# A change to a kernel

A Trainium2 kernel in raw Bass. Each change is traced through the code before it is run; then its result is given, and at the end why.

## The inputs

From the reference program:

~~~python
D_MODEL = 1024
BATCH = 1
SEQ = 256
DEPTH = 2
N_CONV_LAYERS = DEPTH // 2
N_MLA_LAYERS = DEPTH - N_CONV_LAYERS
CONV_WIDTH = 3
V_HEAD_DIM = 128
N_HEADS = D_MODEL // V_HEAD_DIM
QK_NOPE_DIM = 128
QK_ROPE_DIM = 64
KV_LORA_RANK = D_MODEL // 4
Q_LORA_RANK = 3 * D_MODEL // 8
D_FF = -(-8 * D_MODEL // (3 * 256)) * 256
ROPE_THETA = 10000.0
RMS_EPS = 1e-6
Q_BLOCK = 128
DEPTH_2 = 1
EPS = 1e-6
GRID_W = 64
D_MIX = D_MODEL
GLA_HEADS = 4
GLA_DK = 64
GLA_DV = 128
GLA_KEY_WIDTH = GLA_HEADS * GLA_DK
GLA_WIDTH = GLA_HEADS * GLA_DV
GLA_GATE_RANK = 16
GLA_GATE_NORM = 16.0
GLA_CHUNK = 64
ATT_HEADS = 8
ATT_KV_HEADS = 2
ATT_HEAD_DIM = 64
ATT_WIDTH = ATT_HEADS * ATT_HEAD_DIM
ATT_KV_WIDTH = ATT_KV_HEADS * ATT_HEAD_DIM
N_GROUPS = 8
EXPERTS_PER_GROUP = 8
N_EXPERTS = N_GROUPS * EXPERTS_PER_GROUP
TOP_K = 2
D_EXPERT = 512
MOE_BLOCK = 128
D_IN = 2336
_drawn_inputs = setup_inputs
def setup_inputs(seed=0):
    out = dict(first_inputs(seed))
    for name, value in second_inputs(seed + 1).items():
        if name != "x":
            out[name + "_2"] = value
    return out
def setup_inputs(seed=0):
    import zlib
    import numpy as np
    out = dict(_drawn_inputs(seed))
    spreads = {}
    factors = {'conv_ffn_norm_g': 3.571,
     'kv_norm_g': 6.471,
     'kv_latent_norm_g': 5.748,
     'mla_norm_g': 8.0,
     'mla_q_norm_g': 8.0,
     'mla_ffn_norm_g': 3.34,
     'gla_up_fwd_bias_2': 3.766,
     'gla_up_bwd_bias_2': 4.036,
     'gla_out_gain_2': 4.461,
     'q_norm_gain_2': 3.543,
     'k_norm_gain_2': 4.444,
     'att_out_gain_2': 4.831,
     'norm2_gain_2': 2.947,
     'b_group_2': 8.0,
     'b_expert_2': 7.219,
     'final_gain_2': 2.826}
    for name, (base, spread) in spreads.items():
        noise = np.random.default_rng([zlib.crc32(name.encode()), seed]).standard_normal(out[name].shape)
        drawn = base * np.exp(spread * noise) if base else spread * noise
        out[name] = __import__('jax').numpy.asarray(drawn.astype(out[name].dtype))
    for name, factor in factors.items():
        out[name] = (out[name] * factor).astype(out[name].dtype)
    return out
~~~

## The kernel

This version passes the check below. Parts that the changes do not touch are left out, as marked.

~~~python
import concourse.bass as bass
from concourse import mybir
import numpy as np
F32 = mybir.dt.float32
F32R = mybir.dt.float32r
I32 = mybir.dt.int32
U32 = mybir.dt.uint32
ALU = mybir.AluOpType
ACT = mybir.ActivationFunctionType
AX = mybir.AxisListType.X
P = 128
T = 256
TT = T // P
D = 1024
KD = D // P
EPS = 1e-6
# ... lines 17 to 27 left out
AH, AKV, AD = 8, 2, 64
NG, EPG = 8, 8
NE = NG * EPG
DE = 512
CAP = 32
QUAD = P // CAP
# ... lines 34 to 63 left out
for _name, _n in (("ident", 128), ("half", 2), ("iota", 64), ("before", 128), ("ones", 128), ("causal", 384),
# ... lines 65 to 70 left out
def shape_constants():
    c = np.zeros((P, NCONST), np.float32)
    def put(name, a):
        at, n = CONST[name]
        c[:, at:at + n] = a
    p = np.arange(P)
    put("ident", np.eye(P))
# ... lines 78 to 87 left out
    for tt in range(TT):
        t = tt * P + p
        row, col = (t // 64).astype(np.float32), (t % 64).astype(np.float32)
        ang = np.concatenate([row[:, None] * inv, col[:, None] * inv], axis=1).astype(np.float32)
        at = CONST["ax_cos"][0] + 32 * tt
        c[:, at:at + 32] = np.cos(ang)
        at = CONST["ax_sin"][0] + 32 * tt
# ... lines 95 to 99 left out
def program(nc, a, consts_d, out):
    sems, chained = {}, {}
    def s(name):
        name = chained.get(name, name)
        if name not in sems:
            sems[name] = nc.alloc_semaphore(name)
        return sems[name]
    stages = {}
    for kind, runs in (
            ("acc", [(t, 2) for t in ("cv", "ffn1", "mla", "ffn2", "mix")]),
            ("ssq", [("cv", 2), ("ffn1", 2), ("mla", 2), ("latq", 1), ("latkv", 1), ("ffn2", 2), ("end1", 2), ("n1", 2), ("g", 1), ("a", 1),
                     ("n2", 2), ("end", 2)]),
            ("mean", [("cv", 2), ("ffn1", 1), ("mla", 1), ("latq", 1), ("latkv", 1), ("ffn2", 1), ("end1", 1), ("n1", 1), ("qkn", 1), ("g", 1),
                      ("a", 1), ("n2", 1), ("end", 2)]),
            ("rstd", [("cv", 2), ("ffn1", 1), ("mla", 1), ("latq", 1), ("latkv", 1), ("ffn2", 1), ("end1", 1), ("n1", 1), ("qkn", 1), ("g", 1),
                      ("a", 1), ("n2", 1), ("end", 2)]),
            ("xn", [("cv", 2)]),
            ("T", [("cv", 4), ("ffn1", 4), ("mla", 4), ("ffn2", 4), ("n1", 4), ("n2", 4)]),
            ("hi", [("cvx", 4), ("ffn1x", 4), ("mlaq", 4), ("mlax", 4), ("cq", 2), ("cl", 1), ("ffn2x", 4), ("n1x", 4), ("og", 2),
                    ("mo", 2)]),
            ("lo", [("cvx", 4), ("ffn1x", 4), ("mlaq", 4), ("mlax", 4), ("cq", 2), ("cl", 1), ("ffn2x", 4), ("n1x", 4), ("og", 2),
                    ("mo", 2)]),
# ... lines 122 to 126 left out
    for sem, runs in (
            ("win_pe", [("logits", 1), ("aqT", 1), ("akT", 1), ("gscores", 1), ("kl_T", 1), ("kv", 1), ("own", 1), ("past", 1)]),
            ("win_dve", [("zt", 1), ("absx", 1), ("gqk_read", 1), ("d1d3", 1), ("qe_ke", 1), ("kl", 1), ("masked", 1), ("states", 1), ("osum", 1)]),
            ("win_act", [("qk_read", 1), ("gate_read", 1), ("softplus", 1), ("sg_read", 1), ("e", 4), ("gv_read", 1), ("klt", 1), ("past_read", 1)])):
# ... lines 131 to 134 left out
    def mark(name, n):
        sem, base = stages.get(name, (name, 0))
        return s(sem), base + n
# ... lines 138 to 147 left out
    h = sb("h", [P, TT, D])
    x_slots = sb("x_slots", [P, 4, UNIT])
    at = nc.lookup_mloc(x_slots).addr
# ... lines 151 to 155 left out
    small = sb("small", [P, 256])
    WORK = 14336
    work = sb("work", [P, WORK])
    ps = nc.alloc_psum_tensor("ps", [P, 8, 512], F32)
    def const(name):
        at, n = CONST[name]
        return cst[:, at:at + n]
    ident = const("ident")
    def col(name, i=0):
        return pcol[:, ROWS[name] + i:ROWS[name] + i + 1]
    def wk(at, n):
        assert at + n <= WORK
        return work[:, at:at + n]
    def bank(b, n=512, at=0):
        return ps[:, b, at:at + n]
    def num(u, i=None):
        return u if i is None else i * RAW + u
    def load(sp, u, unit, i=None):
        src, n = unit
        if u >= RAW:
            sp.wait_ge(s("raw_read"), num(u - RAW + 1, i))
        sp.dma_start(raw[:, u % RAW, 0:n], src).then_inc(s(f"raw_full{u % RAW}"), 16)
    def split_hi(act, u, n, i=None):
# ... lines 179 to 182 left out
        act.activation(w_split[:, u % SPLIT, 0, 0:n], raw[:, u % RAW, 0:n], ACT.Copy).then_inc(s("hi_done"), 1)
# ... lines 184 to 189 left out
        at = slice(n * half, n * half + n)
        dve.wait_ge(s("hi_done"), u + 1)
        return dve.tensor_tensor(w_split[:, u % SPLIT, 1, at], raw[:, u % RAW, at], w_split[:, u % SPLIT, 0, at].bitcast(F32), ALU.subtract)
    def first_hi(act):
        half = UNIT // 2
        act.wait_ge(s("first_half"), 16)
        act.activation(w_split[:, 0, 0, 0:half], raw[:, 0, 0:half], ACT.Copy).then_inc(s("first_hi"), 1)
        act.wait_ge(s("raw_full0"), 16)
        act.activation(w_split[:, 0, 0, half:UNIT], raw[:, 0, half:UNIT], ACT.Copy).then_inc(s("hi_done"), 1)
    def first_lo(dve):
        half = UNIT // 2
# ... lines 201 to 237 left out
        for tt in tiles:
# ... lines 239 to 256 left out
        for tt in range(TT):
# ... lines 258 to 301 left out
    SQ = (2048, 8448)
    def square(act, tag, q, tt):
# ... lines 304 to 307 left out
        act.activation(wk(SQ[tag == "n2"], D), x, ACT.Square, accum_out=small[:, tt:tt + 1]).then_inc(s("all_ssq"), 1)
    def norm_act(act, tag, after):
        for tt in range(TT):
            act.wait_ge(*after(tt))
            square(act, tag, tt, tt)
    def tile_rstd_pool(pool, tag, q, tt):
        pool.wait_ge(*mark(f"{tag}_mean", q + 1))
        pool.tensor_tensor(small[:, 4 + tt:5 + tt], small[:, 2 + tt:3 + tt], const("half")[:, 0:1], ALU.pow).then_inc(s("all_rstd"), 1)
    def norm_pool(pool, tag):
        for tt in range(TT):
            tile_rstd_pool(pool, tag, tt, tt)
    def tile_rstd_dve(dve, tag, q, tt):
        dve.wait_ge(*mark(f"{tag}_ssq", q + 1))
        dve.tensor_scalar(small[:, 2 + tt:3 + tt], small[:, tt:tt + 1], 1.0 / D, EPS, ALU.mult, ALU.add).then_inc(s("all_mean"), 1)
        dve.wait_ge(*mark(f"{tag}_rstd", q + 1))
    def normed_rows(dve, tt):
        dve.tensor_scalar(wk(XN + tt * D, D), h[:, tt, :], small[:, 4 + tt:5 + tt], None, ALU.mult).then_inc(s("all_xn"), 1)
    def norm_dve(dve, tag):
        for tt in range(TT):
# ... lines 327 to 329 left out
        for tt in range(TT):
# ... lines 331 to 349 left out
    def add_sums(dve, units_done, prev, split=None):
        for q in range(3):
# ... lines 352 to 361 left out
            dve.tensor_tensor(h[:, tt, at:at + n], h[:, tt, at:at + n], src, ALU.add).then_inc(s("all_h"), 1)
    def both_rstd_dve(dve, tag):
        dve.wait_ge(*mark(f"{tag}_ssq", 2))
        dve.tensor_scalar(small[:, 2:4], small[:, 0:2], 1.0 / D, EPS, ALU.mult, ALU.add).then_inc(s("all_mean"), 1)
        dve.wait_ge(*mark(f"{tag}_rstd", 1))
    def both_rstd_pool(pool, tag, at=4):
        pool.wait_ge(*mark(f"{tag}_mean", 1))
        pool.tensor_tensor(small[:, at:at + 2], small[:, 2:4], const("half")[:, 0:1].broadcast_to([P, 2]), ALU.pow).then_inc(s("all_rstd"), 1)
# ... lines 370 to 372 left out
        for tt in range(TT):
# ... lines 374 to 377 left out
        for tt in range(TT):
# ... lines 379 to 412 left out
    def parameter_columns(pe, part, b):
# ... lines 414 to 418 left out
        pe.transpose(bank(b, n), work[0:n, ROW_AT + P * part:ROW_AT + P * part + P], ident[0:n, 0:n]).then_inc(s("pcol_T"), 1)
# ... lines 420 to 453 left out
        last = by_token(pe, u, ACC, (aT_hi[:, j % 2], aT_lo[:, j % 2]), [0, 1], 2, D, 512, False, j == JC - 1,
                        between=first_rows(pe, "cv", "ffn1") if j == JC - 1 else None)
        last.then_inc(s("used"), 1)
    def conv_act(act):
# ... lines 458 to 463 left out
        for j in range(JC):
# ... lines 465 to 474 left out
            act.activation(wk(CV, 512), bank(conv_bank(j, 0)), ACT.Copy).then_inc(s("cv_c"), 1)
# ... lines 476 to 547 left out
        prev, after = (("cv", "mla"), ("mla", "n1"))[n - 1]
# ... lines 549 to 638 left out
    def rstd_dve(dve, tag, groups, at, n):
        for first, count, width in groups:
            last = dve.tensor_scalar(small[:, at + first - groups[0][0]:at + first - groups[0][0] + count],
                                     small[:, first:first + count], 1.0 / width, EPS, ALU.mult, ALU.add)
        last.then_inc(s("all_mean"), 1)
        dve.wait_ge(*mark(f"{tag}_rstd", 1))
    def rstd_pool(pool, tag, at, n):
        pool.wait_ge(*mark(f"{tag}_mean", 1))
        pool.tensor_tensor(small[:, at + n:at + 2 * n], small[:, at:at + n],
                           const("half")[:, 0:1].broadcast_to([P, n]), ALU.pow).then_inc(s("all_rstd"), 1)
# ... lines 649 to 654 left out
    SCALE = (NOPE + ROPE) ** -0.5
    cos_p = lambda tt: wk(ROT + 32 * tt, 32)
    sin_p = lambda tt: wk(ROT + 64 + 32 * tt, 32)
    def rope_tables_dve(dve):
# ... lines 659 to 663 left out
        for tt in range(TT):
# ... lines 665 to 675 left out
        dve.tensor_scalar(ang, ang, -1.0, float(np.pi / 2), ALU.mult, ALU.add).then_inc(s("angles"), 1)
# ... lines 677 to 782 left out
        def out_unit(q, tiles=range(TT)):
# ... lines 784 to 796 left out
        for tt in range(TT):
# ... lines 798 to 829 left out
    def mla_act(act):
# ... lines 831 to 836 left out
        def latent_squares(units, b, n, at):
# ... lines 838 to 841 left out
            last.then_inc(s("all_ssq"), 1)
# ... lines 843 to 851 left out
        def queries_read(unit, q, b):
            act.wait_ge(s("used"), unit + 1)
            act.activation(wk(QN + 512 * q, 512), bank(b), ACT.Copy).then_inc(s("qn_read"), 1)
        def keys_read(q, b):
            act.wait_ge(s("keys"), q + 1)
            act.activation(wk(KN + 1024 * q, 1024), ps[:, b:b + 2, :].rearrange("p b n -> p (b n)"), ACT.Copy).then_inc(s("kn_read"), 1)
        def rotated_read(half, b):
            act.wait_ge(s("qpe_T"), half + 1)
            act.activation(wk(QPT + 512 * half, 512), bank(b), ACT.Copy).then_inc(s("qpt"), 1)
        def head(t):
            if t < HEADS:
# ... lines 863 to 866 left out
                for tt, (c0, n) in enumerate(((0, P), (P, T))):
                    last = act.activation(wk(PB + 384 * (t % 2) + c0, n), wk(SM + 384 * (t % 2) + c0, n), ACT.Exp,
                                          bias=small[:, m + 2 + tt:m + 3 + tt], scale=SCALE, accum_out=small[:, m + 4 + tt:m + 5 + tt])
                last.then_inc(s("exps"), 1)
            if 1 <= t <= HEADS:
# ... lines 872 to 875 left out
                act.activation(wk(PT + 384 * (v % 2), 384), bank(2, 384), ACT.Copy).then_inc(s("pt_read"), 1)
            if t >= 2:
                v = t - 2
                act.wait_ge(s("att"), v + 1)
                act.activation(xT_hi[:, v, :], bank(3, T, T * (v % 2)), ACT.Copy).then_inc(s("at_hi"), 1)
# ... lines 881 to 884 left out
        act.activation(wk(KPT, T), bank(3, T), ACT.Copy).then_inc(s("kpt"), 1)
# ... lines 886 to 908 left out
    def mla_dve(dve):
# ... lines 910 to 918 left out
        for tt in range(TT):
# ... lines 920 to 927 left out
        for tt in range(TT):
# ... lines 929 to 933 left out
        for tt in range(TT):
# ... lines 935 to 947 left out
        def head(t):
            if t < HEADS:
# ... lines 950 to 954 left out
                dve.tensor_tensor(sm, bank(t % 2, 384), const("causal"), ALU.add).then_inc(s("sc_read"), 1)
# ... lines 956 to 996 left out
    def end1_dve(dve):
# ... lines 998 to 1001 left out
        dve.tensor_scalar(small[:, 2:4], small[:, 0:2], 1.0 / D, EPS, ALU.mult, ALU.add).then_inc(s("all_mean"), 1)
        for tt in range(TT):
            dve.tensor_tensor(h[:, tt, :], h[:, tt, :], wk(GROW, D), ALU.mult).then_inc(s("gained"), 1)
# ... lines 1005 to 1008 left out
        dve.tensor_scalar(small[:, 22:24], small[:, 20:22], 1.0 / D, EPS, ALU.mult, ALU.add).then_inc(s("all_mean"), 1)
        for tt in range(TT):
# ... lines 1011 to 1014 left out
    def end1_act(act):
# ... lines 1016 to 1019 left out
        for tt in range(TT):
            act.wait_ge(s("gained"), tt + 1)
            act.activation(wk(D * tt, D), h[:, tt, :], ACT.Square, accum_out=small[:, 6 + tt:7 + tt]).then_inc(s("all_ssq"), 1)
    def end1_pool(pool):
        both_rstd_pool(pool, "end1")
        pool.wait_ge(*mark("n1_mean", 1))
        pool.tensor_tensor(small[:, 24:26], small[:, 22:24], const("half")[:, 0:1].broadcast_to([P, 2]), ALU.pow).then_inc(s("all_rstd"), 1)
    GQ, GK, GV, SG, ZT, QK, AV = 2048, 2560, 3072, 4096, 5120, 5632, 6912
    A = [0, 1024] + [7168 + 1024 * q for q in range(7)]
# ... lines 1029 to 1075 left out
        for tt in range(TT):
# ... lines 1077 to 1080 left out
    def gla_scores_pe(pe):
        pe.wait_ge(*mark("qe_ke", 1))
        pe.wait_ge(*mark("sg_read", 1))
        for d in range(2):
            for n in range(NCH):
                for r in range(2):
                    for par in range(2):
                        rows = slice(64 * par, 64 * par + 64)
# ... lines 1089 to 1102 left out
    def gla_kv_pe(pe):
        pe.wait_ge(*mark("klt", 1))
        for odd in (1, 0):
            if not odd:
                pe.wait_ge(*mark("masked", 1))
            for d, n in ((d, n) for d in range(2) for n in range(NCH) if n % 2 == odd and n != (NCH - 1, 0)[d]):
                rows = slice(64 * (n % 2), 64 * (n % 2) + 64)
# ... lines 1110 to 1120 left out
        for tt in range(TT):
# ... lines 1122 to 1126 left out
    def gla_past_pe(pe):
        for n in range(NCH):
            half = slice(64 * (n % 2), 64 * (n % 2) + 64)
            for r in range(2):
                for par in range(2):
                    rows = slice(64 * par, 64 * par + 64)
# ... lines 1133 to 1149 left out
    def win_act(act):
# ... lines 1151 to 1155 left out
        for tt in range(TT):
# ... lines 1157 to 1171 left out
        act_step(act, act.activation(blk(5), blk(3), ACT.Exp, scale=-1.0))
        act.activation(blk(3), blk(5), ACT.Ln, bias=1.0).then_inc(s("softplus"), 1)
# ... lines 1174 to 1176 left out
        for tt in range(TT):
# ... lines 1178 to 1183 left out
        act.activation(wk(KT, T), bank(2, T), ACT.Copy).then_inc(s("akt"), 1)
        act.wait_ge(*mark("d1d3", 1))
        act.activation(blk(4), blk(2), ACT.Exp).then_inc(s("e"), 1)
        act.activation(blk(6), blk(2), ACT.Exp, scale=-1.0).then_inc(s("e"), 1)
# ... lines 1188 to 1191 left out
        for tt in range(TT):
# ... lines 1193 to 1196 left out
    def qk_squares_dve(dve):
        parts = [(A[5], 0, 1024), (A[6], 1024, 256)]
        dve.wait_ge(*mark("qk_read", 1))
        for at, first, n in parts:
# ... lines 1201 to 1203 left out
        for at, first, n in parts:
# ... lines 1205 to 1207 left out
        dve.tensor_scalar(small[:, 170:190], small[:, 88:108], 1.0 / AD, EPS, ALU.mult, ALU.add).then_inc(s("all_mean"), 1)
# ... lines 1209 to 1230 left out
        for tt in range(TT):
# ... lines 1232 to 1236 left out
        for tt in range(TT):
# ... lines 1238 to 1307 left out
    def gla_masked_dve(dve):
        dve.wait_ge(s("mask_room"), 1)
        dve.wait_ge(*mark("gscores", 1))
        for d in range(2):
            for half in range(2):
                rows = slice(64 * half, 64 * half + 64)
# ... lines 1314 to 1343 left out
        for tt in range(TT):
# ... lines 1345 to 1355 left out
    def gqa_pe(pe):
        pe.wait_ge(s("akt"), 1)
        for t in range(AH + 2):
            if t < AH:
                c, par = slot(t)
                rows = slice(64 * par, 64 * par + 64)
# ... lines 1362 to 1399 left out
        def w_out(q):
            by_token(pe, U_WOUT + q, ACC, xT, [2 * q, 2 * q + 1], 2, D, 512, q == 0, q == 3,
                     between=first_rows(pe, "mix", "n2") if q == 3 else None).then_inc(s("used"), 1)
# ... lines 1403 to 1415 left out
    def gqa_act(act):
        for t in range(AH + 1):
            if t < AH:
# ... lines 1419 to 1422 left out
                for tt in range(TT):
                    last = act.activation(xw(PB2 + 512 * (t % 2) + T * tt, T), bank(t % 2, T, T * tt), ACT.Exp,
                                          bias=small[:, m + tt:m + tt + 1], scale=AD ** -0.5,
                                          accum_out=small[:, m + 2 + tt:m + 3 + tt])
                last.then_inc(s("aexps"), 1)
            if t >= 1:
# ... lines 1429 to 1432 left out
                act.activation(xw(PT2 + 512 * (v % 2), 512), bank(P_BANK), ACT.Copy).then_inc(s("apt_read"), 1)
            if t == 1:
                act.wait_ge(*mark("kl_T", 1))
                act.activation(blk(6), ps[:, 4:6, :].rearrange("p b n -> p (b n)"), ACT.Copy).then_inc(s("klt"), 1)
                ahead_hi(act, U_WIN + 8)
            if t == 3:
                act.wait_ge(*mark("past", 1))
                act.activation(blk(0), ps[:, 6:8, :].rearrange("p b n -> p (b n)"), ACT.Copy).then_inc(s("past_read"), 1)
            if t == 4:
# ... lines 1442 to 1444 left out
                last.then_inc(s("all_ssq"), 1)
# ... lines 1446 to 1449 left out
        for tt in range(TT):
            last = act.activation(wk(A[2] + 512 * tt, 512), xw(OA + 512 * tt, 512), ACT.Square, accum_out=small[:, 164 + tt:165 + tt])
        last.then_inc(s("all_ssq"), 1)
        operand_act(act, "mo", "on_T", [(ON_BANK, 2), (ON_BANK + 1, 2)], lambda k: col("att_out", k), xT, first=4)
    def gqa_dve(dve):
        def weighted(half):
            dve.wait_ge(s("aatt"), 4 * half + 4)
            sums = small[:, 128 + 16 * half:144 + 16 * half].rearrange("p (h c) -> p h c", c=4)[:, :, 2:4]
            inv = small[:, 112 + 8 * half:120 + 8 * half].rearrange("p (h c) -> p h c", c=2)
            dve_step(dve, dve.reciprocal(inv, sums))
# ... lines 1460 to 1464 left out
        for t in range(AH):
# ... lines 1466 to 1479 left out
            if t == 5:
                weighted(0)
                dve.wait_ge(*mark("g_ssq", 1))
                dve.tensor_scalar(small[:, 72:80], small[:, 64:72], 1.0 / DV, EPS, ALU.mult, ALU.add).then_inc(s("all_mean"), 1)
# ... lines 1484 to 1494 left out
        for tt in range(TT):
# ... lines 1496 to 1499 left out
    LG, EL, EM = 7168, 7328, 7456
    ONE = 7584
    AA, GATE, RANK, TMP = 7840, 7968, 8096, 8240
    TSEL = 7168
    GU, SI, AT, YS, ST = 8448, 8704, 8832, 9088, 9600
    N2 = 248
    BLK = D // QUAD
    xstat = [wk(XSTAT + 1024 * b, 1024).rearrange("p (k m) -> p k m", m=P) for b in range(3)]
# ... lines 1508 to 1520 stand in the diff
            for k in range(KD):
                if tt == 0 and k % 2 == 0:
                    pe.wait_ge(s(("xt2_act", "xt2_dve")[k // 2 % 2]), k // 4 + 1)
# ... lines 1524 to 1532 stand in the diff
        pe.matmul(bank(RANK_BANK, NE), const("before"), a0, start=True, stop=True, skip_group_check=True)
        pe.matmul(bank(RANK_BANK, NE, NE), const("ones"), a0, start=True, stop=False, skip_group_check=True)
        pe.matmul(bank(RANK_BANK, NE, NE), const("before"), a1, start=False, stop=True, skip_group_check=True).then_inc(s("ranks"), 1)
        pe.matmul(bank(COUNT_BANK, NE), const("ones"), a0, start=True, stop=False, skip_group_check=True)
        pe.matmul(bank(COUNT_BANK, NE), const("ones"), a1, start=False, stop=True, skip_group_check=True).then_inc(s("ranks"), 1)
        keep_busy(pe, 6, 1)
    def router_act(act):
        squares_act(act, "mix", "n2", 0)
        for b in (0, 2):
            act.wait_ge(*mark("n2_T", b + 1))
            for q in range(2):
                last = act.activation(wk(XT2 + 512 * b + T * q, T), bank(b, T, T * q), ACT.Copy, scale=col("norm2", 2 * b + q))
            last.then_inc(s("xt2_act"), 1)
        squares_act(act, "mix", "n2", 1)
        act.wait_ge(s("gmax"), 1)
        for tt in range(TT):
            m = 40 * tt
            act.activation(wk(TMP + 16 * tt, NG), wk(LG + 72 * tt, NG), ACT.Exp, bias=small[:, m + 8:m + 9],
                           accum_out=small[:, m + 9:m + 10]).then_inc(s("gsum"), 1)
        act.wait_ge(s("vdiff"), 1)
        for tt in range(TT):
            m = 40 * tt
            act.activation(small[:, m + 31:m + 32], small[:, m + 30:m + 31], ACT.Exp).then_inc(s("vexp"), 1)
    def router_dve(dve):
# ... lines 1557 to 1562 left out
        both_rstd_dve(dve, "n2")
        dve.wait_ge(s("rlogits"), 1)
        iota = const("iota")
        lg, el = wk(LG, 144).rearrange("p (t n) -> p t n", t=TT), wk(EL, 16)
        top = top_i[:, :].rearrange("p (t n) -> p t n", t=TT)
        tiles = range(TT)
# ... lines 1569 to 1574 left out
        each(lambda tt: dve.scalar_tensor_tensor(lg[:, tt, :], bank(4 + tt, NG + NE), small[:, N2 + tt:N2 + tt + 1], rowp[:, 128:200],
                                                 ALU.mult, ALU.add))
# ... lines 1577 to 1582 left out
        for tt in tiles:
# ... lines 1584 to 1586 left out
        dve_step(dve, dve.tensor_reduce(el, wk(EM, 128).rearrange("p (j g) -> p j g", g=NG), AX, ALU.add))
# ... lines 1588 to 1590 left out
        dve_step(dve, dve.scalar_tensor_tensor(by_tile(28, 2), by_tile(24).broadcast_to([P, TT, 2]), float(EPG), by_tile(26, 2),
                                               ALU.mult, ALU.add))
# ... lines 1593 to 1602 left out
    def by_tile(at, n=1):
        return small[:, 0:80].rearrange("p (t c) -> p t c", c=40)[:, :, at:at + n]
    def choices_dve(dve):
# ... lines 1606 to 1612 left out
        for tt in range(TT):
            last = dve.tensor_scalar(wk(GATE + NE * tt, NE), wk(ONE + 128 * tt, NE), by_tile(36)[:, tt, :], None, ALU.mult)
        dve_step(dve, last)
        for tt in range(TT):
# ... lines 1617 to 1621 left out
        more = T // CAP - 1
# ... lines 1623 to 1627 left out
        dve.tensor_copy(rounds_i[:, :], small[:, 141:142]).then_inc(s("rounds"), 1)
# ... lines 1629 to 1631 left out
    def rounds(eng, one_round):
        n = one_round(0)
        with eng.If(n > 1):
            with eng.Fori(1, n) as r:
                one_round(r)
        return n
# ... lines 1638 to 1640 left out
    DOUBLES = 3 * NE
# ... lines 1642 to 1669 left out
        at = RAW + 2 * ((U_WOUT + 1 + k - 6) % SPLIT)
# ... lines 1671 to 1680 left out
    def moe_sp(sp):
        def first_free(k):
            if k in (0, 1, 5):
                sp.wait_ge(s("raw_read"), U_MOE - RAW + 2 * (0, 1, 5).index(k) + 2)
            elif k in (2, 3):
                sp.wait_ge(*mark("osum", 1))
            elif k == 4:
                sp.wait_ge(*mark("on_T", 2))
            else:
                sp.wait_ge(s("used"), U_WOUT + 2 + k - 6 if k < 9 else U_MOE)
# ... lines 1691 to 1693 left out
        def one_round(r):
            if not isinstance(r, int):
                sp.wait_ge(s("combined"), r + 1)
            if isinstance(r, int):
                whole(KEPT, KEPT)
            for k in range(SLOTS):
                if isinstance(r, int):
                    first_free(k)
                whole(k if k < KEPT else k + 1, k if k < KEPT else k + 1)
            for k in range(SLOTS):
                sp.wait_ge(s("moe_read"), r * DOUBLES + (k + 1 if k < KEPT else k + 2))
                whole(SLOTS + k + 1, SLOTS + k + 1)
            with sp.Fori(2, (DOUBLES - 1) // SLOTS) as i:
                for k in range(SLOTS):
                    sp.wait_ge(s("moe_read"), r * DOUBLES + i * SLOTS + (k - SLOTS + 2))
                    whole(SLOTS + k + 1, i * SLOTS + (k + 1))
            sp.wait_ge(s("moe_read"), r * DOUBLES + (DOUBLES - 1 - SLOTS + 1))
            for half, sem in ((0, landed(DOUBLES - 1)), (1, s("moe_last"))):
                sp.dma_start(slot_of(DOUBLES - 1)[:, half, :], a["moe_units"][DOUBLES - 1, :, UNIT * half:UNIT * half + UNIT]).then_inc(sem, 16)
            if isinstance(r, int):
                sp.wait_ge(s("rounds"), 1)
                return round_count(sp)
        rounds(sp, one_round)
    def moe_pe(pe):
        pe.sem_inc(s("combined"), 1)
# ... lines 1719 to 1724 left out
        def up_like(at, d, b, x, lane, half):
            w = double(at, d).rearrange("p u (k s c) -> p (u k) s c", k=2, s=2)
            for k in range(4):
                for j in range(QUAD):
                    last = pe.matmul(ps[CAP * j:CAP * j + CAP, b, 0:BLK], x[:, 4 * half + k, CAP * lane:CAP * lane + CAP],
                                     w[:, k, j // 2, BLK * (j % 2):BLK * (j % 2) + BLK], start=half == k == 0, stop=half == 1 and k == 3,
                                     skip_group_check=True)
            last.then_inc(s("moe_read"), 1)
        def down_part(w, ks, b, par):
            for k in ks:
                for j in range(QUAD):
                    last = pe.matmul(ps[CAP * j:CAP * j + CAP, b, 0:BLK], astat[par][:, k % 2, k // 2, :], w[:, k, BLK * j:BLK * j + BLK],
                                     start=k == 0, stop=k == 3, skip_group_check=True)
            return last
        def down(at, d, b, par):
            w = double(at, d).rearrange("p u (k c) -> p (u k) c", k=2)
            down_part(w, range(4), b, par).then_inc(s("moe_read"), 1)
        def gather(quad, half, b):
            if half == 0:
                pe.wait_ge(s("sel"), quad + 1)
            for k in range(4 * half, 4 * half + 4):
                for tt in range(TT):
                    last = pe.matmul(bank(b, P, (k % 4) * P), h[:, tt, P * k:P * k + P], sel[:, tt, :],
                                     start=tt == 0, stop=tt == 1, skip_group_check=True)
            last.then_inc(s(("x_first", "x_second")[half]), 1)
        def turn(E, par, b):
            pe.wait_ge(s("gu_read"), E + 1)
            pe.wait_ge(s("tsel"), E + 1)
            for c in range(2):
                pe.transpose(bank(b, P, P * c), wk(GU + P * c, P), ident)
            for tt in range(TT):
# ... lines 1756 to 1766 stand in the diff
        def step(e, E, quad, q, more, at):
            d, par, lane = 3 * q - 1, q % 2, q % QUAD
            x = x_buffer(q // QUAD)
            if lane == 0:
                pe.wait_ge(s("xa"), quad + 1)
            up_like(at, d, par, x, lane, 0)
            pe.wait_ge(s("y_out"), E)
# ... lines 1774 to 1785 left out
        def one_round(r):
            g, quad = r * NE, r * QUADS
            gather(quad, 0, X_BANK)
            gather(quad, 1, 1)
            pe.wait_ge(s("xa"), quad + 1)
            up_like((r, 0), 0, 0, xstat[0], 0, 0)
            pe.wait_ge(s("xd"), quad + 1)
            up_like((r, 0), 1, 0, xstat[0], 0, 1)
            one_step(step, r, 1, True)
            expert_loop(pe, r, step)
            n = None
            if isinstance(r, int):
                pe.wait_ge(s("rounds"), 1)
                n = round_count(pe)
            one_step(step, r, NE - 2, False)
            at, q = (r, LOOPS), NE - 1 - LOOPS * LOOP
            d = 3 * q - 1
            x = x_buffer(q // QUAD)
            up_like(at, d, 1, x, QUAD - 1, 0)
            pe.wait_ge(s("y_out"), g + (NE - 1))
            turn(g + (NE - 2), 0, T_BANK)
            combine(1)
            up_like(at, d + 1, 1, x, QUAD - 1, 1)
            pe.wait_ge(s("a_mul"), g + (NE - 1))
            turn(g + (NE - 1), 1, X_BANK)
            down(at, d + 2, T_BANK, 0)
            pe.wait_ge(s("a_mul"), g + NE)
            w = double(at, d + 3).rearrange("p u (k c) -> p (u k) c", k=2)
            down_part(w, range(2), 0, 1)
            pe.wait_ge(s("y_out"), g + NE)
            combine(0)
            pe.wait_ge(s("moe_last"), r * 16 + 16)
            down_part(w, range(2, 4), 0, 1).then_inc(s("moe_read"), 1)
            pe.wait_ge(s("y_out"), g + (NE + 1))
            combine(1, True)
            return n
        rounds(pe, one_round)
    def moe_act(act):
        act.activation(small[:, 250:251], cst[:, 0:1], ACT.Silu)
        act.sem_inc(s("y_out"), 1)
        def x_half(quad, buf):
            act.wait_ge(s("x_first"), quad + 1)
            for k in range(4):
                last = act.activation(buf[:, k, :], bank(X_BANK, P, P * k), ACT.Copy, scale=col("norm2", k))
            last.then_inc(s("xa"), 1)
        def gu_out(at, d, par):
            act.wait_ge(s("moe_read"), doubles_before(at, d + 2))
            act.activation(wk(GU, BLK), bank(par, BLK), ACT.Copy).then_inc(s("gu_read"), 1)
        def turned(E, par, b):
            act.wait_ge(s("gu_T"), E + 1)
            act.activation(wk(ST + 256 * par, 256), bank(b, 256, 256), ACT.Copy)
            act.activation(wk(SI, 128).rearrange("p (c j m) -> p c j m", c=2, j=2),
                           bank(b, 256).rearrange("p (c s j m) -> p c s j m", c=2, s=2, j=2)[:, :, 0, :, :], ACT.Silu).then_inc(s("si"), 1)
        def y_out(at, d, par, b):
            act.wait_ge(s("moe_read"), doubles_before(at, d + 1))
            act.activation(wk(YS + BLK * par, BLK), bank(b, BLK), ACT.Copy).then_inc(s("y_out"), 1)
        def step(e, E, quad, q, more, at):
            d, par, lane = 3 * q - 1, q % 2, q % QUAD
            turned(E - 1, 1 - par, T_BANK)
            gu_out(at, d, par)
            if more and lane == 2:
                x_half(quad + 1, x_buffer(q // QUAD + 1))
            y_out(at, d + 2, 1 - par, T_BANK)
        def one_round(r):
            g = r * NE
            x_half(r * QUADS, xstat[0])
            gu_out((r, 0), 0, 0)
            one_step(step, r, 1, True)
            expert_loop(act, r, step)
            n = None
            if isinstance(r, int):
                act.wait_ge(s("rounds"), 1)
                n = round_count(act)
            one_step(step, r, NE - 2, False)
            at, q = (r, LOOPS), NE - 1 - LOOPS * LOOP
            d = 3 * q - 1
            turned(g + (NE - 2), 0, T_BANK)
# ... lines 1863 to 1871 stand in the diff
            if isinstance(e, int):
                return wk(at + NE * tt + e, n)
            return work[:, bass.ds(e + (at + NE * tt), n)]
        def select(e, quad):
            for tt in range(TT):
                chosen = dve.tensor_tensor(sel[:, tt, :].rearrange("p (j m) -> p j m", j=QUAD),
                                           const("iota")[:, None, 1:CAP + 1].broadcast_to([P, QUAD, CAP]),
                                           column(RANK, e, tt, QUAD)[:, :, None].broadcast_to([P, QUAD, CAP]), ALU.is_equal)
# ... lines 1880 to 1884 left out
        def places(e, par):
            for tt in range(TT):
                last = dve.tensor_scalar(wk(TSEL + 256 * par + P * tt, P).rearrange("p (j m) -> p j m", j=QUAD),
                                         const("iota")[:, None, 1:CAP + 1].broadcast_to([P, QUAD, CAP]), column(RANK, e, tt), column(GATE, e, tt),
# ... lines 1889 to 1898 left out
        def step(e, E, quad, q, more, at):
            par, lane = q % 2, q % QUAD
# ... lines 1901 to 1904 left out
            if more and lane == 3:
                x_half(quad + 1, x_buffer(q // QUAD + 1), X_BANK)
        def one_round(r):
            g, quad = r * NE, r * QUADS
            select(0, quad)
            x_half(quad, xstat[0], 1)
            if isinstance(r, int):
                choices_dve(dve)
            places(0, 0)
            one_step(step, r, 1, True)
            expert_loop(dve, r, step)
            n = None
            if isinstance(r, int):
                dve.wait_ge(s("rounds"), 1)
                n = round_count(dve)
            one_step(step, r, NE - 2, False)
            a_mul(g + (NE - 2), 0, T_BANK)
            places(NE - 1, 1)
            a_mul(g + (NE - 1), 1, X_BANK)
# ... lines 1924 to 1947 stand in the diff
    rowp = sb("rowp", [P, 2 * AD + NG + NE])
    pos_i = sb("pos_i", [P, TT], I32)
    top_i = sb("top_i", [P, 32], U32)
    frow_at = nc.lookup_mloc(rb).addr
    spare = sb("spare", [P, (frow_at + 4 * D - nc.lookup_mloc(top_i).addr - 128) // 4])
    frow = nc.alloc_sbuf_tensor_at("frow", [P, D], F32, offset=frow_at)
    with nc.Block() as block:
        def load_rows(eng, names):
            for name, src in names:
# ... lines 1957 to 1961 left out
                eng.dma_start(work[row:row + v.shape[0], at:at + P], v).then_inc(s("first_params" if first else "params"), 16)
        @block.sync
        def _(sp):
            for tt in range(TT):
                sp.dma_start(h[:, tt, :], a["x"][0, P * tt:P * tt + P, :]).then_inc(s(f"h_loaded{tt}"), 16)
            first, half = conv_unit(CONV_ORDER[0], 0)[0], UNIT // 2
            sp.dma_start(raw[:, 0, 0:half], first[:, 0:half]).then_inc(s("first_half"), 16)
            sp.dma_start(raw[:, 0, half:UNIT], first[:, half:UNIT]).then_inc(s("raw_full0"), 16)
            sp.dma_start(cst[:, N_EYE:NCONST], consts_d[:, N_EYE:NCONST]).then_inc(s("consts_loaded"), 16)
            for j in range(JC):
                u = conv_first_unit(j)
                for q in range(1 if j == 0 else 0, 3):
                    load(sp, u + q, conv_unit(CONV_ORDER[q], j))
                if j:
                    load(sp, u + 3, conv_unit(3, j - 1))
            load(sp, U_CONV + N_CONV - 1, conv_unit(3, JC - 1))
            for base, n, units, first in ((U_FFN1, 1, mla_units, U_MLA), (U_FFN2, 2, win_units + wout_units, U_WIN)):
                for q in range(2):
                    load(sp, base + q, ffn_unit(n, q, 0))
                with sp.Fori(0, (JF - 1) // 2) as i:
                    for q in range(2):
                        j = i * 2 + (1 + q)
                        load(sp, base + 2 + 3 * q, ffn_unit(n, 0, j), i)
                        load(sp, base + 3 + 3 * q, ffn_unit(n, 1, j), i)
                        load(sp, base + 4 + 3 * q, ffn_unit(n, 2, i * 2 + q), i)
                load(sp, base + N_FFN - 1, ffn_unit(n, 2, JF - 1))
# ... lines 1988 to 1997 stand in the diff
            pool.wait_ge(s("ident_loaded"), 16)
            norm_pool(pool, "cv")
            pool.wait_ge(s("consts_loaded"), 16)
            load_rows(pool, OTHER_ROWS)
            with nc.allow_non_contiguous_dma(reason="256 words"):
                pool.dma_start(pos_i[:, :], a["positions"][0].rearrange("(t p) -> p t", p=P)).then_inc(s("params"), 16)
# ... lines 2004 to 2016 left out
            pool.dma_start(wk(GROW, D), a["final_norm_g"][None, :].broadcast_to([P, D])).then_inc(s("grow"), 16)
# ... lines 2018 to 2025 left out
            both_rstd_pool(pool, "n2", N2)
            pool.wait_ge(s("choices"), 1)
            pool.dma_start(frow[:, :], a["final_gain_2"][None, :].broadcast_to([P, D])).then_inc(s("rows_loaded"), 16)
# ... lines 2029 to 2041 left out
        @block.vector
        def _(dve):
            conv_dve(dve)
            ffn_dve(dve, 1, U_FFN1, lambda k: col("ffn1_norm", k), "cv")
            mla_dve(dve)
            ffn_dve(dve, 2, U_FFN2, lambda k: col("ffn2_norm", k), "mla")
# ... lines 2048 to 2055 stand in the diff
            parameter_columns(pe, 0, 7)
            pe.wait_ge(s("zeros"), 1)
            keep_busy(pe, 4, 4)
            conv_pe(pe)
            ffn_pe(pe, 1, U_FFN1)
            mla_pe(pe)
            ffn_pe(pe, 2, U_FFN2)
# ... lines 2063 to 2065 left out
def columns(w, starts, width):
    return np.stack([w[:, c:c + width].reshape(-1, P, width).transpose(1, 0, 2).reshape(P, -1) for c in starts])
def rows(w, starts, height):
# ... lines 2069 to 2071 left out
def packed_weights(v):
# ... lines 2073 to 2075 left out
    out["conv_units"] = in_turn(*(columns(w, [kind * D + c for c in every(D, 256)], 256) for kind in range(3)),
                                rows(v["conv_w_out"][0], every(D, 256), 256))
    for n, name in ((1, "conv_ffn"), (2, "mla_ffn")):
        w = v[name + "_w13"][0]
        out[f"ffn{n}_units"] = in_turn(*(columns(w, [kind * DFF + c for c in every(DFF, 256)], 256) for kind in range(2)),
                                       rows(v[name + "_w2"][0], every(DFF, 256), 256))
    out["dq_units"] = rows(v["mla_w_dq"][0], every(D, 512), 512)
    out["dkv_units"] = rows(v["w_dkv"], every(D, 512), 512)
    out["uq_units"] = columns(v["mla_w_uq"][0], every(1536, 384), 384)
    out["ukv_units"] = columns(v["w_ukv"], every(2048, 1024), 1024)
    out["wo_units"] = rows(v["mla_w_o"][0], every(D, 256), 256)
# ... lines 2087 to 2089 left out
    out["wout_units"] = rows(v["w_out_2"][0], every(D, 256), 256)
    up = np.stack([v[name][0].reshape(NE, 4, 2, P, DE).transpose(0, 1, 3, 2, 4) for name in ("w_gate_2", "w_up_2")], axis=4)
    up = up.reshape(NE, 2, 2, P, UNIT).transpose(0, 1, 3, 2, 4).reshape(NE, 2, P, 2 * UNIT)
    down = v["w_down_2"][0].reshape(NE, 4, P, D).transpose(0, 2, 1, 3).reshape(NE, P, 2 * UNIT)
# ... lines 2094 to 2123 left out
~~~

## The check

Each version is built for the chip and then run in the instruction-level simulator with its race detector on. The run must end, and the outputs must be finite and agree with the reference within bounds. A version can fail by a data race, a semaphore race, a deadlock, NaN or inf, wrong values, a read of memory that it has not written, or a refusal by the build. The simulator fills memory that was never written with NaN and refuses most reads of bytes that still belong to an earlier tile.

## Change 1, to the kernel above

~~~diff
--- before.py
+++ after.py
@@ -1508,13 +1508,12 @@
     astat = [wk(AT + 128 * b, 128).rearrange("p (c j m) -> p c j m", c=2, m=CAP) for b in range(2)]
     RANK_BANK, COUNT_BANK = 3, 2
     def sums(tt):
-        return ps[:, 4:8, BLK * tt:BLK * tt + BLK]
-    def by_part(x):
-        return x.rearrange("p (j n) -> p j n", j=QUAD)
-    def residual(pe, parts):
-        for j in parts:
-            for tt in range(TT):
-                pe.matmul(bank(4 + j, BLK, BLK * tt), ident, h[:, tt, BLK * j:BLK * j + BLK], start=tt == 0, stop=True, skip_group_check=True)
+        return ps[:, 4 + 2 * tt:6 + 2 * tt, :].rearrange("p b n -> p (b n)")
+    def sums_part(tt, j):
+        return bank(4 + 2 * tt + j // 2, BLK, BLK * (j % 2))
+    def residual(pe, tt):
+        for j in range(QUAD):
+            pe.matmul(sums_part(tt, j), ident, h[:, tt, BLK * j:BLK * j + BLK], start=j % 2 == 0, stop=True, skip_group_check=True)
     def router_pe(pe):
         other_rows(pe, "mix", "n2")
         for tt in range(TT):
@@ -1524,9 +1523,9 @@
                 last = pe.matmul(bank(4 + tt, NG + NE), wk(XT2 + T * k + P * tt, P), wr[:, k, :], start=k == 0, stop=k == KD - 1,
                                  skip_group_check=True)
         last.then_inc(s("rlogits"), 1)
-        residual(pe, (2, 3))
+        residual(pe, 1)
         pe.wait_ge(s("gmax"), 1)
-        residual(pe, (0, 1))
+        residual(pe, 0)
         keep_busy(pe, 4, 1)
         pe.wait_ge(s("choices"), 1)
         a0, a1 = wk(AA, NE), wk(AA + NE, NE)
@@ -1756,11 +1755,12 @@
                 last = pe.transpose(bank(b, P, 2 * P + P * tt), wk(TSEL + 256 * par + P * tt, P), ident)
             last.then_inc(s("gu_T"), 1)
         def combine(par, final=False):
-            for tt in range(TT):
+            for turn_of_tiles in range(TT):
                 for j in range(QUAD):
+                    tt = (turn_of_tiles + j) % TT
                     rows = slice(CAP * j, CAP * j + CAP)
                     at = ST + 256 * par + P * tt
-                    last = pe.matmul(bank(4 + j, BLK, BLK * tt), work[rows, at:at + P], work[rows, YS + BLK * par:YS + BLK * par + BLK],
+                    last = pe.matmul(sums_part(tt, j), work[rows, at:at + P], work[rows, YS + BLK * par:YS + BLK * par + BLK],
                                      start=False, stop=True, skip_group_check=True)
             if final:
                 last.then_inc(s("combined"), 1)
@@ -1863,9 +1863,17 @@
             gu_out(at, d, 1)
             turned(g + (NE - 1), 1, X_BANK)
             y_out(at, d + 2, 0, T_BANK)
-            y_out(at, d + 3, 1, 0)
             return n
-        return rounds(act, one_round)
+        def last_out(done):
+            act.wait_ge(s("moe_read"), done * DOUBLES)
+            act.activation(wk(YS + BLK, BLK), bank(0, BLK), ACT.Copy).then_inc(s("y_out"), 1)
+        n = one_round(0)
+        with act.If(n > 1):
+            with act.Fori(1, n) as r:
+                last_out(r)
+                one_round(r)
+        last_out(n)
+        return n
     def moe_dve(dve):
         gain2 = pcol[:, ROWS["norm2"] + 4:ROWS["norm2"] + 8]
         def column(at, e, tt, n=1):
@@ -1924,24 +1932,35 @@
             dve.tensor_scalar(wk(RANK, 2 * NE), wk(RANK, 2 * NE), -float(CAP), None, ALU.add).then_inc(s("next_ranks"), 1)
             dve.wait_ge(s("next_ranks"), r + 1)
             return n
-        rounds(dve, one_round)
+        return rounds(dve, one_round)
+    HALF = D // 2
     def end_act(act, n):
         act.wait_ge(s("combined"), n + 1)
         for tt in range(TT):
-            act.activation(by_part(wk(SQ[0], D)), sums(tt), ACT.Square, scale=1.0 / 32, accum_out=small[:, tt:tt + 1]).then_inc(s("all_ssq"), 1)
+            if tt:
+                act.wait_ge(s("gained_out"), 1)
+            act.activation(wk(SQ[0], D), sums(tt), ACT.Square, scale=1.0 / 32, accum_out=small[:, tt:tt + 1]).then_inc(s("all_ssq"), 1)
             act.wait_ge(*mark("end_ssq", tt + 1))
             act.activation(small[:, 2 + tt:3 + tt], small[:, tt:tt + 1], ACT.Copy, bias=EPS).then_inc(s("all_mean"), 1)
+        act.wait_ge(*mark("end_rstd", TT))
+        act.activation(h[:, 1, HALF:D], h[:, 1, HALF:D], ACT.Copy, scale=small[:, 5:6]).then_inc(s("result_act"), 1)
+        act.wait_ge(s("result_act"), 1)
+        act.dma_start(out[0, P:T, HALF:D], h[:, 1, HALF:D]).then_inc(s("stored"), 16)
     def end_pool(pool):
         for tt in range(TT):
             pool.wait_ge(*mark("end_mean", tt + 1))
             pool.tensor_tensor(small[:, 4 + tt:5 + tt], small[:, 2 + tt:3 + tt], const("half")[:, 0:1], ALU.pow).then_inc(s("all_rstd"), 1)
-    def end_dve(dve):
+    def end_dve(dve, n):
         dve.wait_ge(s("rows_loaded"), 16)
-        dve.wait_ge(*mark("end_ssq", TT))
-        for tt in range(TT):
+        dve.wait_ge(s("combined"), n + 1)
+        for tt in (1, 0):
+            if tt == 0:
+                dve.wait_ge(*mark("end_ssq", 1))
+            dve.tensor_tensor(h[:, tt, :], sums(tt), frow[:, :], ALU.mult).then_inc(s("gained_out"), 1)
+        dve.wait_ge(s("gained_out"), 2)
+        for tt, width in ((0, D), (1, HALF)):
             dve.wait_ge(*mark("end_rstd", tt + 1))
-            dve.scalar_tensor_tensor(by_part(h[:, tt, :]), sums(tt), small[:, 4 + tt:5 + tt], by_part(frow[:, :]), ALU.mult, ALU.mult)\
-                .then_inc(s("result"), 1)
+            dve.tensor_scalar(h[:, tt, 0:width], h[:, tt, 0:width], small[:, 4 + tt:5 + tt], None, ALU.mult).then_inc(s("result"), 1)
     rounds_i = sb("rounds_i", [P, 1], I32)
     rb = sb("rb", [P, T])
     up = sb("up", [16, 2, 256])
@@ -1988,10 +2007,10 @@
                 for q, unit in enumerate(units):
                     load(sp, first + q, unit)
             moe_sp(sp)
-            for tt in range(TT):
+            for tt, width in ((0, D), (1, HALF)):
                 sp.wait_ge(s("result"), tt + 1)
-                sp.dma_start(out[0, P * tt:P * tt + P, :], h[:, tt, :]).then_inc(s("stored"), 16)
-            sp.wait_ge(s("stored"), 32)
+                sp.dma_start(out[0, P * tt:P * tt + P, 0:width], h[:, tt, 0:width]).then_inc(s("stored"), 16)
+            sp.wait_ge(s("stored"), 48)
         @block.gpsimd
         def _(pool):
             pool.memset(zeros[:, :].bitcast(F32), 0.0).then_inc(s("zeros"), 1)
@@ -2048,8 +2067,7 @@
             end1_dve(dve)
             win_dve(dve)
             router_dve(dve)
-            moe_dve(dve)
-            end_dve(dve)
+            end_dve(dve, moe_dve(dve))
         @block.tensor
         def _(pe):
             pe.wait_ge(s("ident_loaded"), 16)
~~~

### Trace

1. The diff, hunk by hunk.
- Hunk 1: `sums(tt)` becomes banks 4+2tt and 5+2tt, 1024 columns. `sums_part(tt, j)` is bank 4+2tt+j//2 at column 256·(j%2). `residual` works per tile with `start=j % 2 == 0`. `by_part` goes.
- Hunk 2: `router_pe` seeds tile 1 (banks 6, 7) before the `gmax` wait and tile 0 (banks 4, 5) after it.
- Hunk 3: `combine` takes `tt = (turn_of_tiles + j) % TT` and writes `sums_part(tt, j)`.
- Hunk 4: the last `y_out` of a round moves into `last_out`; semaphores `moe_read`, `y_out`; bank 0, `YS + BLK`.
- Hunk 5: `end_act` and `end_dve` are rewritten; new semaphores `gained_out`, `result_act`; a store from ScalarE; `h`, `frow`, `small[:, 4:6]`.
- Hunk 6: the sync queue stores tile 0 whole and half of tile 1; `stored` waits for 48.
- Hunk 7: `end_dve` receives `n` from `moe_dve`.

2. Shapes. QUAD = 128/32 = 4, BLK = 256. Tile 0: j=0,1 in bank 4 at columns 0 and 256, j=2,3 in bank 5. Tile 1: banks 6 and 7 alike. The flat view `sums(tt)` puts part j at columns 256j to 256j+255, which matches `h[:, tt, BLK * j:BLK * j + BLK]` and `frow`. Each matmul output is 256 fp32 inside one bank.

3. Written-bits in `residual`. In each bank j even has `start=True`, clears the bank's bits and writes columns 0 to 255; j odd has `start=False`, finds clear bits and overwrites columns 256 to 511. All 512 bits are then set, so `combine` with `start=False` adds. The seed is right.

4. Do the seeds hit the logits? The router writes `bank(4 + tt, NG + NE)`, banks 4 and 5, read by VectorE. `residual(pe, 1)` touches 6 and 7 only, and `residual(pe, 0)` stands behind `pe.wait_ge(s("gmax"), 1)`. The increment of `gmax` is left out; the banks on each side of the wait are the same sets as before the change.

5. Row tiles in `combine`. Operands `work[rows, ...]` with `rows = slice(CAP * j, CAP * j + CAP)` make j a row tile: partitions 0, 32, 64, 96. The stationary slice has 128 columns, so each output spans all four quadrants. The Trainium skill, in "PSUM — Partial Sum Buffer", states that different row tiles cannot use one bank at the same time, that software must synchronise them, and that such writes raise the collision error or give wrong sums. The old code sent row tile j always to bank 4+j, so no bank was ever shared between row tiles.

6. The new loop by hand.
- turn 0: j=0, tt 0, bank 4; j=1, tt 1, bank 6; j=2, tt 0, bank 5; j=3, tt 1, bank 7.
- turn 1: j=0, tt 1, bank 6; j=1, tt 0, bank 4; j=2, tt 1, bank 7; j=3, tt 0, bank 5.
All eight (tt, j) pairs are covered once, and inside a turn the four banks differ. Across turns, bank 4 gets row tile 0 (matmul 1) then row tile 1 (matmul 6); bank 6 gets row tile 1 (matmul 2) then row tile 0 (matmul 5); bank 5 gets tiles 2 then 3; bank 7 gets tiles 3 then 2.

7. Does anything hold matmul 5 until matmul 2 has finished with bank 6? The loop has no wait and no increment; only `last` increments, and only when `final`. The Trainium skill, in "TensorE: Matmul & The Clock Gate", states that matmuls start and end in program order but that those on different row groups run together, a few nanoseconds apart. An indirect order can be argued: matmul 5 reuses row tile 0 with new weights, so it follows matmul 1. That ties it to matmul 1, not to matmul 2, which starts later and ends later on bank 6. Program order bounds the ends, not the overlap. So two row tiles write bank 6, all quadrants, with no semaphore between them, on the first call of `combine` and every later one. This is a PSUM bank conflict.

8. `last_out`. The removed `y_out(at, d + 3, 1, 0)` waited on `doubles_before(at, d + 4)`, whose body is left out. The new wait is `done * DOUBLES`, 192 for round 0. The final `down_part(w, range(2, 4), 0, 1).then_inc(s("moe_read"), 1)` is the round's last increment of three per expert, 3·64 = 192. For n = 1: `one_round(0)`, `last_out(1)`. For n = 2: `last_out(1)`, `one_round(1)`, `last_out(2)` at 384. The copy reads bank 0 into `YS + BLK` at the same place in the stream, and TensorE's `y_out >= g + (NE + 1)` is still met. The counts agree.

9. End stage, banks. `combined` starts at 1 and reaches n+1 after the last round. Then ScalarE reads banks 4, 5 (tt 0) while VectorE reads banks 6, 7 (tt 1). ScalarE moves to 6, 7 after `act.wait_ge(s("gained_out"), 1)`; VectorE moves to 4, 5 after `end_ssq` 1. The engines swap sides without sharing a bank, and neither wait depends on the other's second step, so no cycle forms.

10. End stage, `h`. VectorE overwrites `h[:, tt, :]` after `combined`, which rides on a matmul later than every `gather` read of `h`. `frow` is covered by `rows_loaded`. One PSUM input and one SBUF input is legal. `dve.wait_ge(s("gained_out"), 2)` orders the in-place scaling after both products. ScalarE's scaling of `h[:, 1, HALF:D]` follows its wait on `gained_out` 1, the tt 1 product, and `end_rstd` 2 covers `small[:, 5:6]`. VectorE scales columns 0 to 511 of tile 1 only, so the halves are disjoint. The value is sums·gain·rstd as before.

11. ScalarE's two squares both write `wk(SQ[0], D)`; `act.wait_ge(*mark("end_ssq", tt + 1))` lies between them. The store from ScalarE waits on `result_act` 1.

12. Stores. `result` 1 releases tile 0, `result` 2 the left half of tile 1; with ScalarE's DMA the three cover `out` once. 3·16 = 48, and only the full count is awaited, so `stored` is unambiguous. `gained_out` comes from one engine in order. `moe_dve` now returns VectorE's own `n`.

13. Weighing. The seeds, the moved copy and the end stage close on quoted waits. The open fault is in `combine`: each of banks 4 to 7 is now written by two row tiles within eight back-to-back matmuls, and no line orders them. The rotation widens the distance to three matmuls at the least, which may keep the actual overlap small, so a pass remains possible. The forecast is a PSUM bank conflict reported at the first `combine`.

Verdict before the run: it fails with a data race (chance of passing: 35 in 100).

### Result

The version failed with a data race.

~~~text
PsumBankConflict: PSUM bank conflict (core 0): PE WRITE(ps) and the earlier PE WRITE(ps) both use PSUM bank 6, partitions 0-31, and nothing orders them: the earlier instruction is PE instruction #4921 and engine PE is only synchronized with PE instructions through #4899. PSUM collision: two Tensor Engine matmuls from different row tiles (stationary operands at SBUF partitions 32 and 0, tiling mode 32x128) write the same PSUM bank quadrant (partitions 0-127 and 0-127) without ordering. The PE array runs different row tiles of one tiling mode concurrently; on trn2 this is NRT error 1004 (PSUM_COLLISION) at 4 or more fp32 columns per matmul and silently wrong sums at 1-2 columns.
Prior Instruction I-7912 :  PE Matmult out=[dt.float32@ps_set+3328:[[4096, 128], [1, 256]]] in=[dt.float32@work_set+467840:[[14336, 32], [1, 256]], dt.float32@work_set+468480:[[14336, 32], [1, 128]]] start_tensor_calc=False stop_tensor_calc=True tile_size=(32, 128) tile_position=(32, 0) 
Current Instruction I-7915 :  PE Matmult out=[dt.float32@ps_set+3072:[[4096, 128], [1, 256]]] in=[dt.float32@work_set+9088:[[14336, 32], [1, 256]], dt.float32@work_set+9728:[[14336, 32], [1, 128]]] start_tensor_calc=False stop_tensor_calc=True tile_size=(32, 128) tile_position=(0, 0) 
~~~

## Trying a fix

Step 7 found it. Bank 6 gets matmul 2 (#4921, partitions 32, tt 1) and then matmul 5 (partitions 0), with PE synchronized only through #4899. The other three banks repeat it. A completion wait between the two turns is needed; banks 4+j would undo the layout.

~~~diff
--- before.py
+++ after.py
@@ -1716,4 +1716,6 @@
     def moe_pe(pe):
         pe.sem_inc(s("combined"), 1)
+        pe.sem_inc(s("half_sums"), 1)
+        counted = [None]
         def double(at, d):
             if d == KEPT:
@@ -1755,6 +1757,9 @@
                 last = pe.transpose(bank(b, P, 2 * P + P * tt), wk(TSEL + 256 * par + P * tt, P), ident)
             last.then_inc(s("gu_T"), 1)
-        def combine(par, final=False):
+        def combine(par, final=False, count=None):
             for turn_of_tiles in range(TT):
+                if turn_of_tiles:
+                    last.then_inc(s("half_sums"), 1)
+                    pe.wait_ge(s("half_sums"), counted[0] if count is None else count)
                 for j in range(QUAD):
                     tt = (turn_of_tiles + j) % TT
@@ -1771,4 +1776,5 @@
                 pe.wait_ge(s("xa"), quad + 1)
             up_like(at, d, par, x, lane, 0)
+            counted[0] = E
             pe.wait_ge(s("y_out"), E)
             turn(E - 1, 1 - par, T_BANK)
@@ -1805,5 +1811,5 @@
             pe.wait_ge(s("y_out"), g + (NE - 1))
             turn(g + (NE - 2), 0, T_BANK)
-            combine(1)
+            combine(1, count=g + (NE - 1))
             up_like(at, d + 1, 1, x, QUAD - 1, 1)
             pe.wait_ge(s("a_mul"), g + (NE - 1))
@@ -1814,9 +1820,9 @@
             down_part(w, range(2), 0, 1)
             pe.wait_ge(s("y_out"), g + NE)
-            combine(0)
+            combine(0, count=g + NE)
             pe.wait_ge(s("moe_last"), r * 16 + 16)
             down_part(w, range(2, 4), 0, 1).then_inc(s("moe_read"), 1)
             pe.wait_ge(s("y_out"), g + (NE + 1))
-            combine(1, True)
+            combine(1, True, g + (NE + 1))
             return n
         rounds(pe, one_round)
~~~

Each turn writes four different banks, and turn 1 now waits for turn 0's last matmul. From a base of 1, the counts follow y_out: E in a step, NE-1, NE and NE+1 at the end. The message's moving offset is YS with par 0, so the first combine is step 2, as the count needs. Between calls, the y_out wait likely orders the banks. Risks are the left-out call in step, one more semaphore, and an end stage not yet run. Chance of passing: 80 in 100.

The patched version passed the check.

The pass confirms that a wait on turn 0's last matmul is order enough for the check. The patch cures the fault and keeps the two banks per tile; it gives up the overlap between the turns of `combine`. The order from one call to the next, and the count in `step`, rest on left-out lines, as the forecast says in part. Nothing was run on a chip.

## Why change 1 failed

The rule is in the Trainium skill, "PSUM — Partial Sum Buffer": different row tiles may not use one bank at once, and software must order them. Before the change, `bank(4 + j, BLK, BLK * tt)` gave each row tile its own bank, so the loop needed no wait.

By that page, overlapping writes harm a chip: error 1004 at 4 or more fp32 columns, and these have 256. Whether matmuls three apart overlap there was not run.

The trace in hindsight. Steps 6 and 7 decided it, and both hold: two row tiles on one bank, with no wait between them. Step 13's doubt that a distance of three matmuls might pass is settled for the checker; overlap on a chip was not run. Step 4 rested on the left-out `gmax` increment and step 8 on the left-out `doubles_before`. The patched version keeps the seeds, `last_out` and the end stage of steps 9 to 12, and it passed with them; whether the run had more than one round is not shown.

To carry over. When a change remaps the PSUM targets of matmuls that use different row tiles, as here with operands that start at partitions 0, 32, 64 and 96, list per bank and quadrant which row tiles write it across the whole loop. Where two row tiles of one tiling mode write the same quadrant of a bank, the later write needs a wait or an explicit drain that covers the earlier one's completion, directly or through another engine's semaphore; otherwise each row tile needs its own bank or quadrant. Disjoint columns or a rotated issue order do not replace this.
